# A change to a kernel

A Trainium2 kernel in raw Bass. Each change is traced through the code before it is run; then its result is given, and at the end why.

## The inputs

From the reference program:

~~~python
D_MODEL = 1024
BATCH = 1
SEQ = 512
DEPTH = 2
CHUNK = 64
HEAD_DIM = 64
A_HEADS = 8
A_LEFT_CHUNKS = 8
A_BAND = (A_LEFT_CHUNKS + 1) * CHUNK
REL_CLIP = 128
A_WIDTH = A_HEADS * HEAD_DIM
B_HEADS = 8
B_KV_HEADS = 2
B_WINDOW = 128
B_LEFT_CHUNKS = B_WINDOW // CHUNK - 1
B_BAND = (B_LEFT_CHUNKS + 1) * CHUNK
B_WIDTH = B_HEADS * HEAD_DIM
B_KV_WIDTH = B_KV_HEADS * HEAD_DIM
N_BRANCHES = 2
IN_COLS = 3 * A_WIDTH + B_WIDTH + 2 * B_KV_WIDTH + N_BRANCHES * D_MODEL
D_FF = 2816
N_EXPERTS = 8
TOP_K = 2
D_FF_EXPERT = 1408
N_DENSE = (DEPTH + 1) // 2
N_MOE = DEPTH // 2
EPS = 1e-6
NEG_INF = -1e30
kernel_name = "hybrid_chunk_relpos_swa_sink_moe"
_drawn_inputs = setup_inputs
def setup_inputs(seed: int = 0) -> dict:
    key = jax.random.key(seed)
    ks = jax.random.split(key, 20)
    def nrm(k, shape, scale):
        return jax.random.normal(k, shape, jnp.float32) * scale
    return {
        "x": nrm(ks[0], (BATCH, SEQ, D_MODEL), 1.0),
        "norm_mix": 1.0 + nrm(ks[1], (DEPTH, D_MODEL), 0.05),
        "w_in": nrm(ks[2], (DEPTH, D_MODEL, IN_COLS), D_MODEL ** -0.5),
        "b_gate": nrm(ks[3], (DEPTH, N_BRANCHES * D_MODEL), 0.1),
        "rel_bias": nrm(ks[4], (DEPTH, A_HEADS, 2 * REL_CLIP + 1), 0.1),
        "sinks": nrm(ks[5], (DEPTH, B_HEADS), 0.5),
        "w_branch_a": nrm(ks[6], (DEPTH, A_WIDTH, D_MODEL), A_WIDTH ** -0.5),
        "w_branch_b": nrm(ks[7], (DEPTH, B_WIDTH, D_MODEL), B_WIDTH ** -0.5),
        "w_out": nrm(ks[8], (DEPTH, D_MODEL, D_MODEL), D_MODEL ** -0.5),
        "norm_ffn": 1.0 + nrm(ks[9], (DEPTH, D_MODEL), 0.05),
        "ffn_w_gate": nrm(ks[10], (N_DENSE, D_MODEL, D_FF), D_MODEL ** -0.5),
        "ffn_w_up": nrm(ks[11], (N_DENSE, D_MODEL, D_FF), D_MODEL ** -0.5),
        "ffn_w_down": nrm(ks[12], (N_DENSE, D_FF, D_MODEL), D_FF ** -0.5),
        "w_router": nrm(ks[13], (N_MOE, D_MODEL, N_EXPERTS), D_MODEL ** -0.5),
        "moe_w_gate": nrm(ks[14], (N_MOE, N_EXPERTS, D_MODEL, D_FF_EXPERT), D_MODEL ** -0.5),
        "moe_w_up": nrm(ks[15], (N_MOE, N_EXPERTS, D_MODEL, D_FF_EXPERT), D_MODEL ** -0.5),
        "moe_w_down": nrm(ks[16], (N_MOE, N_EXPERTS, D_FF_EXPERT, D_MODEL), D_FF_EXPERT ** -0.5),
        "norm_final": 1.0 + nrm(ks[17], (D_MODEL,), 0.05),
    }
def setup_inputs(seed=0):
    import zlib
    import numpy as np
    out = dict(_drawn_inputs(seed))
    spreads = {}
    factors = {'b_gate': 3.989, 'rel_bias': 2.921, 'sinks': 3.804}
    for name, (base, spread) in spreads.items():
        noise = np.random.default_rng([zlib.crc32(name.encode()), seed]).standard_normal(out[name].shape)
        drawn = base * np.exp(spread * noise) if base else spread * noise
        out[name] = __import__('jax').numpy.asarray(drawn.astype(out[name].dtype))
    for name, factor in factors.items():
        out[name] = (out[name] * factor).astype(out[name].dtype)
    return out
~~~

## The kernel

This version passes the check below. Parts that the changes do not touch are left out, as marked.

~~~python
from contextlib import ExitStack
import concourse.bass as bass
from concourse import mybir
F32 = mybir.dt.float32
F32R = mybir.dt.float32r
BF16 = mybir.dt.bfloat16
U32 = mybir.dt.uint32
I32 = mybir.dt.int32
ALU = mybir.AluOpType
ACT = mybir.ActivationFunctionType
AX = mybir.AxisListType
P = 128
D = 1024
T = 512
DEPTH = 2
KD = D // P
TT = T // P
HEADS = 8
HD = 64
D_FF = 2816
KF = D_FF // P
EPS = 1e-6
SCALE = HD ** -0.5
MASKED = -1e30
UNIT = 8 * P
RAW = 4
SPL = 2
N_PROJ, N_V, N_GATE, N_BR, N_OUT = 13, 5, 16, 8, 8
U_V = N_PROJ
U_GATE = U_V + N_V
U_BR = U_GATE + N_GATE
U_OUT = U_BR + N_BR
N_MIX = U_OUT + N_OUT
N_GU = 2 * KF
DOWN_TILES = (8, 8, 6)
N_DOWN = 3 * KD
N_FFN = N_GU + N_DOWN
MIX_START = (0, N_MIX + N_FFN)
FFN_START = N_MIX
STEPS = 2 * HEADS * TT
# ... lines 41 to 55 left out
def build_kernel(nc, xT, g_mix, w_in, b_gate, rel_ext, sinks, w_a, w_b, w_out, g_ffn, w_gu, w_down, w_router,
                 moe_gu, moe_down, g_ffn_row, g_final_row, out):
    ctx = ExitStack()
    with ctx:
        def sb(name, shape, dt=F32, where=ctx):
            return where.enter_context(nc.sbuf_tensor(name, shape, dt))
        def sem(name):
            return ctx.enter_context(nc.semaphore(name))
# ... lines 64 to 72 left out
        rinv = sb("rinv", [P, 2 * DEPTH, TT])
        gains = sb("gains", [P, 2 * DEPTH, KD])
# ... lines 75 to 82 left out
        attn = ExitStack()
# ... lines 84 to 87 left out
        merged = sb("merged", [P, N_GATE, T], F32R, merged_place)
        merged_place.close()
        k_hi = sb("k_hi", [P, HEADS, T], F32R, attn)
        k_lo = sb("k_lo", [P, HEADS, T], F32R, attn)
        kb_hi = sb("kb_hi", [P, 2, T], F32R, attn)
        kb_lo = sb("kb_lo", [P, 2, T], F32R, attn)
        q_both = sb("q_both", [P, 2 * HEADS, T], F32R, attn)
        v_both = sb("v_both", [P, TT, 2 * N_V, P], F32R, attn)
        probs = sb("probs", [P, 2, T], F32, attn)
        pT_hi = sb("pT_hi", [P, PT_BLOCKS, P], F32R, attn)
        pT_lo = sb("pT_lo", [P, PT_BLOCKS, P], F32R, attn)
        bias = norm[:, 0:2 * P]
# ... lines 100 to 106 stand in the diff
        nfar = sb("nfar", [P, DEPTH, HEADS], F32, attn)
        bg = sb("bg", [P, DEPTH, N_GATE], F32, attn)
        stat = sb("stat", [P, 6, 4], F32, attn)
        attn.close()
        ffn = ExitStack()
        a_hi = sb("a_hi", [P, KF, T], F32R, ffn)
        a_lo = sb("a_lo", [P, KF, T], F32R, ffn)
        silu = sb("silu", [P, 2, T], F32, ffn)
        act = sb("act", [P, 2, T], F32, ffn)
        ffn.close()
        routed = ExitStack()
        x_rows = sb("x_rows", [P, TT, D], F32, routed)
# ... lines 119 to 126 left out
        before = sb("before", [P, P], BF16, routed)
# ... lines 128 to 143 left out
        xt_hi = sb("xt_hi", [P, KD, P], F32R, expert)
        xt_lo = sb("xt_lo", [P, KD, P], F32R, expert)
        xt_both = sb("xt_both", [P, KD, P], F32R, expert)
        m_silu = sb("m_silu", [P, SLOTS, T], F32, expert)
        m_act = sb("m_act", [P, SLOTS, T], F32, expert)
        at_hi = sb("at_hi", [P, KFE, P], F32R, expert)
        at_lo = sb("at_lo", [P, KFE, P], F32R, expert)
        at_both = sb("at_both", [P, KFE, P], F32R, expert)
        m_other = sb("m_other", [TAIL, 2, T], F32, expert)
        y_stage = sb("y_stage", [P, SLOTS, D], F32, expert)
        expert.close()
        logits_T = y_stage[:, 0, 0:T]
        def y_of(t):
            return y_in[:, t, :, :] if t < 2 else h_rows[:, 2 * (t - 2):2 * (t - 1), :]
        h_dram = nc.dram_tensor("h_dram", [T + 1, D], F32, kind="Internal").ap()
        y_dram = nc.dram_tensor("y_dram", [2 * T, D], F32, kind="Internal").ap()
        ps = ctx.enter_context(nc.psum_tensor("ps", [P, 8, T], F32))
        S_BANK, T_BANK, O_BANK, SUM_BANK = 2, 4, 6, 7
        SQ_BANK, IDLE_BANK = 2, 6
        UNIT_BANKS, LOGIT_BANK = (0, 1, 4, 5), 6
        raw_full = [sem(f"raw_full{i}") for i in range(RAW)]
        hi_ready, lo_ready = sem("hi_ready"), sem("lo_ready")
        unit_done = sem("unit_done")
        gains_in, small_in = sem("gains_in"), sem("small_in")
        x_in = [sem(f"x_in{k}") for k in range(KD)]
        basics, consts = sem("basics"), sem("consts")
        const_step = sem("const_step")
        drained_act, drained_dve = sem("drained_act"), sem("drained_dve")
        x_updated, squared, summed = sem("x_updated"), sem("squared"), sem("summed")
        mean_ready, norm_root, rinv_ready, diag_ready, rinv_spread = (sem(n) for n in ("mean_ready", "norm_root", "rinv_ready", "diag_ready", "rinv_spread"))
        rms_ready, h_hi_ready, h_lo_ready = sem("rms_ready"), sem("h_hi_ready"), sem("h_lo_ready")
# ... lines 175 to 181 stand in the diff
        pT_ready, pT_hi_ready, pT_lo_ready, pv_done = sem("pT_ready"), sem("pT_hi_ready"), sem("pT_lo_ready"), sem("pv_done")
        y_moved, y_added, y_hi_ready, y_lo_ready = sem("y_moved"), sem("y_added"), sem("y_hi_ready"), sem("y_lo_ready")
        gated, merged32, merged_hi, merged_lo = sem("gated"), sem("merged32"), sem("merged_hi"), sem("merged_lo")
        silu_ready, act_ready, a_hi_ready, a_lo_ready = sem("silu_ready"), sem("act_ready"), sem("a_hi_ready"), sem("a_lo_ready")
        out_sent = sem("out_sent")
        m_full = [sem(f"m_full{i}") for i in range(M_RAW)]
        m_hi_ready, m_lo_ready, m_done = sem("m_hi_ready"), sem("m_lo_ready"), sem("m_done")
        ident_ready, rows_turned, rows_copied = sem("ident_ready"), sem("rows_turned"), sem("rows_copied")
        logits_ready, logits_turned = sem("logits_ready"), sem("logits_turned")
        gap_ready, gap_exp = sem("gap_ready"), sem("gap_exp")
        route_consts, route_step, picks_ready, ranks_ready = sem("route_consts"), sem("route_step"), sem("picks_ready"), sem("ranks_ready")
        places_ready, lists_summed, lists_ready, counts_ready = sem("places_ready"), sem("lists_summed"), sem("lists_ready"), sem("counts_ready")
        pool_step = sem("pool_step")
        rows_in = sem("rows_in")
        zero_row_sent, h_row_sent = sem("zero_row_sent"), sem("h_row_sent")
        xg_in = [sem("xg_in0"), sem("xg_in1")]
        xt_turned, xt_hi_ready, xt_lo_ready = sem("xt_turned"), sem("xt_hi_ready"), sem("xt_lo_ready")
        m_silu_ready, m_act_ready = sem("m_silu_ready"), sem("m_act_ready")
        at_turned, at_hi_ready, at_lo_ready = sem("at_turned"), sem("at_hi_ready"), sem("at_lo_ready")
        y_copied = sem("y_copied")
        tail_clear, tail_moved, tail_summed, tail_up = sem("tail_clear"), sem("tail_moved"), sem("tail_summed"), sem("tail_up")
        y_sent = [sem("y_sent0"), sem("y_sent1")]
        stage_free = sem("stage_free")
        moe_done = sem("moe_done")
        y_back = [sem(f"y_back{t}") for t in range(TT)]
        mixed, mix_step, sq_ready, root_ready, inv_ready, scaled, pool_out, dve_out = sem("mixed"), sem("mix_step"), sem("sq_ready"), sem("root_ready"), sem("inv_ready"), sem("scaled"), sem("pool_out"), sem("dve_out")
        N_SMALL = 5
        def expert_units():
            for c, nb in enumerate(CHUNKS):
                for what in ("gate", "up"):
                    for j in range(4):
                        yield what, c, j, 2 * nb * P
            for f in range(KFE):
                yield "down", 0, f, D
        UNITS = list(expert_units())
        assert len(UNITS) == M_UNITS and M_UNITS % M_RAW == 0 and M_UNITS % M_SPL == 0
        CHUNK_END = {c: {w: max(u for u, x in enumerate(UNITS) if x[0] == w and x[1] == c) for w in ("gate", "up")}
                     for c in range(len(CHUNKS))}
# ... lines 220 to 234 left out
        def step(s):
            hh, qb = s // TT, s % TT
            if hh < HEADS:
                return dict(hh=hh, qb=qb, a=True, rows=HD * (hh % 2), v=hh, keys=(k_hi[:, hh, :], k_lo[:, hh, :]),
                            k0=0, nk=(qb + 1) * P)
            j, g = (hh - HEADS) // 2, hh % 2
            k0 = max(qb - 1, 0) * P
            return dict(hh=hh, qb=qb, a=False, rows=HD * g, v=HEADS + g, head=j + 4 * g, keys=(kb_hi[:, g, :], kb_lo[:, g, :]),
                        k0=k0, nk=(qb + 1) * P - k0)
        def own_blocks(s):
            st = step(s)
            nb, q = st["nk"] // P, s % 2
            if st["qb"] < 2:
                return slice(q, q + 7 * (nb - 1) + 1, 7)
            b = 2 + 2 * (st["k0"] // P - (0 if st["a"] else 1)) + q
# ... lines 250 to 258 left out
        def gain_of(j):
            return j // 2 + DEPTH * (j % 2)
# ... lines 261 to 272 left out
        def halves(u):
            own, other = (slice(0, HD), slice(HD, P)), (slice(HD, P), slice(0, HD))
# ... lines 275 to 283 left out
        def _(sp):
            def load(n, src):
                if n >= RAW:
                    sp.wait_ge(lo_ready, n - RAW + 1)
                sp.dma_start(raw[:, n % RAW, 0:src.shape[1]], src).then_inc(raw_full[n % RAW], 16)
            def expert_unit(e, u):
# ... lines 290 to 292 left out
                sp.dma_start(m_raw[:, u % M_RAW, 0:cols], src[bass.ds(e, 1), row, :, :].rearrange("e p c -> p (e c)")
                             ).then_inc(m_full[u % M_RAW], 16)
            def load_x(k):
                sp.dma_start(xs[:, k, :], xT[:, k, :]).then_inc(x_in[k], 16)
            sp.dma_start(gains[:, 0:DEPTH, :], g_mix).then_inc(gains_in, 16)
# ... lines 298 to 300 left out
            load(1, w_in[0, 1])
            for k in range(2, KD):
                load_x(k)
            load(2, w_in[0, 2])
            load(3, w_in[0, 3])
            sp.dma_start(bg[:], b_gate).then_inc(small_in, 16)
            for layer in range(DEPTH):
                sp.dma_start(sink[:, layer, :], bass.AP(tensor=sinks.tensor, offset=layer * HEADS, ap=[[0, P], [1, HEADS]])).then_inc(small_in, 16)
                sp.dma_start(far[:, layer, :], bass.AP(tensor=rel_ext.tensor, offset=layer * HEADS * 384,
                                                       ap=[[0, P], [384, HEADS]]), allow_slow_non_contiguous=True).then_inc(small_in, 16)
            for layer in range(DEPTH):
                n = MIX_START[layer]
                for u in range(0 if layer else RAW, U_BR):
                    load(n + u, w_in[layer, u])
                    if n + u == RAW:
                        sp.dma_start(gains[:, DEPTH:2 * DEPTH, :], g_ffn).then_inc(gains_in, 16)
                for j, (which, i) in enumerate(BRANCHES):
                    load(n + U_BR + j, (w_a, w_b)[which][layer, i])
                for u in range(N_OUT):
                    load(n + U_OUT + u, w_out[layer, u])
                    if layer == DEPTH - 1 and u >= 3:
                        if u == 3:
                            sp.wait_ge(unit_done, n + U_OUT)
                        for v in FIRST_LOADS[u - 3]:
                            expert_unit(0, v)
                if layer == 0:
                    for u in range(N_GU):
                        load(FFN_START + u, w_gu[u])
# ... lines 329 to 332 left out
            def weights(first, sections):
                with sp.Fori(0, sections) as i:
                    own, following = i % EXPERTS, (i + 1) % EXPERTS
                    for u in range(M_UNITS):
                        sp.wait_ge(m_lo_ready, i * M_UNITS + (first * M_UNITS + u + 1))
                        expert_unit(own if u + M_RAW < M_UNITS else following, u + M_RAW)
            for t in range(TT):
                sp.wait_ge(rows_copied, t + 1)
                sp.dma_start(h_dram[t * P:(t + 1) * P, :], h_rows[:, t, :]).then_inc(h_row_sent, 16)
            for sl in range(SLOTS):
                sp.wait_ge(xg_in[sl], 16)
            weights(0, N_SEC)
            sp.dma_start(gf_row[:], bass.AP(tensor=g_final_row.tensor, offset=0, ap=[[0, P], [1, D]])).then_inc(rows_in, 16)
            sp.wait_ge(counts_ready, 1)
            with sp.If(sp.value_load(most[0:1, 0:1], min_val=0, max_val=T) > CAP):
                weights(N_SEC, MORE_SEC)
            sp.wait_ge(moe_done, 1)
            for t in range(TT):
                sp.dma_start(y_of(t), y_dram[2 * t * P:2 * (t + 1) * P, :].rearrange("(p c) d -> p c d", c=2)
                             ).then_inc(y_back[t], 16)
            for t in range(TT):
                if t < 2:
                    sp.wait_ge(pool_out, t + 1)
                else:
                    sp.wait_ge(dve_out, t - 1)
                sp.dma_start(out[t * P:(t + 1) * P, :], x_rows[:, t, :]).then_inc(out_sent, 16)
            sp.wait_ge(out_sent, 16 * TT)
        @block.gpsimd
        def _(pool):
            pool.memset(idle[:], 0.0)
            pool.memset(eps[:], EPS).then_inc(basics, 1)
            pool.memset(ident[:], 0.0).then_inc(const_step, 1)
            pool.memset(ones[:], 1.0)
            pool.memset(mean_of[:], 1.0 / D).then_inc(basics, 1)
            pool.wait_ge(const_step, 1)
# ... lines 368 to 386 stand in the diff
                    pool.wait_ge(drained_dve, layer * N_PROJ + u + 1)
                    for own, hi, lo, other in halves(u):
                        pool.dma_start(hi[other, :], hi[own, :]).then_inc(k_doubled, 16)
                        pool.dma_start(lo[other, :], lo[own, :]).then_inc(k_doubled, 16)
            def after_step(layer, s):
                pool.wait_ge(probs_ready, layer * STEPS + min(s, STEPS - 1) + 1)
            def gate_lo(layer, g, half):
                n = MIX_START[layer] + U_GATE + g + 2
                c0, c1 = half * UNIT // 2, (half + 1) * UNIT // 2
                hi, lo = split_of(n, c0, c1)
                if half == 0:
                    pool.wait_ge(hi_ready, n + 1)
                    pool.wait_ge(lo_ready, n)
                ins = pool.tensor_tensor(lo, raw[:, n % RAW, c0:c1], hi.bitcast(F32), ALU.subtract)
                if half == 1:
                    ins.then_inc(lo_ready, 1)
# ... lines 403 to 421 stand in the diff
                pool.tensor_copy(bias_t[:, H % 2, T:T + 1], sink[:, layer, head:head + 1]).then_inc(bias_ready, 1)
                pool.wait_ge(bias_ready, H + 1)
            def head_hi(layer, hh):
                H = layer * 2 * HEADS + hh
                r = step(4 * hh)["rows"]
                pool.wait_ge(y_added, H + 1)
                pool.tensor_copy(y_tiles(hh)[0][r:r + HD, :], y_sum[r:r + HD, :]).then_inc(y_hi_ready, 1)
                pool.wait_ge(y_hi_ready, H + 1)
            def head_lo(layer, hh):
                H = layer * 2 * HEADS + hh
                r = step(4 * hh)["rows"]
                y_hi, y_lo = y_tiles(hh)
                pool.tensor_tensor(y_lo[r:r + HD, :], y_sum[r:r + HD, :], y_hi[r:r + HD, :].bitcast(F32),
                                   ALU.subtract).then_inc(y_lo_ready, 1)
                pool.wait_ge(y_lo_ready, H + 1)
            for layer in range(DEPTH):
# ... lines 438 to 465 left out
            pool.wait_ge(bias_masked, DEPTH * HEADS)
# ... lines 467 to 469 left out
            one(pool.affine_select(out=before[:], in_=before[:], compare_op=ALU.is_gt, fill=0.0, base=0,
                                   pattern=[[1, P]], channel_multiplier=-1))
            one(pool.iota(rt[:, 0, :, :], [[0, TT], [-1, EXPERTS]], base=EXPERTS, channel_multiplier=0,
                          allow_small_or_imprecise_dtypes=True))
            one(pool.iota(rt[:, 1, :, :], [[0, TT], [SLOTS, EXPERTS]], base=0, channel_multiplier=0,
                          allow_small_or_imprecise_dtypes=True))
            for c in range(2):
                mine = slice(c * TT, (c + 1) * TT)
                one(pool.iota(entry[:, mine, 0], [[P, TT]], base=-PAD_H, channel_multiplier=1, allow_small_or_imprecise_dtypes=True))
                one(pool.iota(entry[:, mine, 1], [[2 * P, TT]], base=c - PAD_Y, channel_multiplier=2, allow_small_or_imprecise_dtypes=True))
            one(pool.iota(numbers[:], [[1, P]], base=0, channel_multiplier=0, allow_small_or_imprecise_dtypes=True))
# ... lines 481 to 498 left out
            def gather(p, second_round=False):
                for sl in range(SLOTS):
                    def rows_in_slot(n):
                        pool.indirect_dma_start(
                            out=xg[0:n, sl, :], out_offset=None, in_=h_dram,
                            in_offset=bass.IndirectOffsetOnAxis(ap=lists[0:n, SLOTS * p + sl, 0:1], axis=0)).then_inc(xg_in[sl], 16)
# ... lines 505 to 508 left out
            def moves(first, sections):
                for p in range(first, first + sections):
# ... lines 511 to 518 left out
                    for sl in range(SLOTS):
                        pool.wait_ge(y_copied, SLOTS * p + SLOTS + sl + 1)
                        where_used(p, sl, first > 0, lambda n: pool.indirect_dma_start(
                            out=y_dram, out_offset=bass.IndirectOffsetOnAxis(ap=lists[0:n, SLOTS * p + sl, 1:2], axis=0),
# ... lines 523 to 540 left out
        def _(act_):
# ... lines 542 to 545 left out
                    A.wait_ge(unit_done, n - SPL + 1)
                A.activation(split_of(n, 0, cols)[0], raw[:, n % RAW, 0:cols], ACT.Copy).then_inc(hi_ready, 1)
            def square(i, k):
                if i < KD:
                    A.wait_ge(x_in[k], 16)
                else:
                    A.wait_ge(x_updated, i - KD + 1)
                if i >= 2:
                    A.wait_ge(summed, i - 1)
                A.activation(ps[:, SQ_BANK + i % 2, :], xs[:, k, :], ACT.Square).then_inc(squared, 1)
            def warm_root():
                A.activation(warm[:], eps[:], ACT.Sqrt)
# ... lines 558 to 567 stand in the diff
                A.wait_ge(rows_turned, q + 1)
                rows = ps[:, x_bank(q):x_bank(q) + 2, :].rearrange("p b c -> p (b c)")
                if q < TT:
                    A.activation(h_rows[:, t, :], rows, ACT.Copy, scale=rinv[:, 3, t:t + 1]).then_inc(rows_copied, 1)
                else:
                    A.activation(x_rows[:, t, :], rows, ACT.Copy).then_inc(rows_copied, 1)
            def expert_hi(full, u):
                A.wait_ge(m_full[u % M_RAW], full)
                cols = UNITS[u % M_UNITS][3]
                A.activation(m_hi[:, u % M_SPL, 0:cols], m_raw[:, u % M_RAW, 0:cols], ACT.Copy).then_inc(m_hi_ready, 1)
            def h_split_hi(i):
                j, k = i // KD, i % KD
# ... lines 580 to 606 left out
            for layer in range(DEPTH):
# ... lines 608 to 625 left out
                        A.activation(hi[own, :], ps[own, unit_bank(u), :], ACT.Copy,
                                     scale=SCALE if 4 <= u < 12 else 1.0).then_inc(kq_hi_ready, 1)
                def v_copy(u):
                    i = layer * N_V + u
                    A.wait_ge(vT_turned, i + 1)
                    A.activation(v_both[:, :, 2 * u:2 * (u + 1), 0:HD],
                                 ps[:, T_BANK + i % 2, :].rearrange("p (t h c) -> p t h c", h=2, c=HD),
                                 ACT.Copy).then_inc(v_hi_ready, 1)
                for u in range(N_V - 1):
                    n = n0 + U_V + u
                    A.wait_ge(unit_done, n + 1)
                    split_hi(n + 2)
# ... lines 638 to 645 stand in the diff
                v_copy(N_V - 1)
                for tick in range(STEPS + 6):
                    if 2 <= tick < STEPS + 2:
# ... lines 649 to 655 stand in the diff
                                     ps[:, T_BANK + s % 2, 0:st["nk"]].rearrange("p (b c) -> p b c", c=P),
                                     ACT.Copy).then_inc(pT_hi_ready, 1)
                    if tick < STEPS:
                        s, st = layer * STEPS + tick, step(tick)
                        A.wait_ge(nmax_ready, s + 1)
                        c = s % 4
                        if st["a"]:
                            A.activation(probs[:, s % 2, 0:st["nk"]], ps[:, S_BANK + s % 2, 0:st["nk"]], ACT.Exp, scale=-1.0,
                                         bias=stat[:, 1, c:c + 1], accum_out=stat[:, 2, c:c + 1]).then_inc(exp_ready, 1)
                        else:
                            A.activation(probs[:, s % 2, 0:st["nk"] + 1], probs[:, s % 2, 0:st["nk"] + 1], ACT.Exp, scale=-1.0,
                                         bias=stat[:, 1, c:c + 1], accum_out=stat[:, 2, c:c + 1]).then_inc(exp_ready, 1)
# ... lines 668 to 672 left out
                    if (tick - 6) in GATES_AT:
                        g = GATES_AT[tick - 6]
                        A.wait_ge(gate_scaled, layer * N_GATE + g + 1)
                        A.activation(gates[:, g, :], gates[:, g, :], ACT.Tanh, scale=0.5,
                                     bias=bg[:, layer, g:g + 1]).then_inc(drained_act, 1)
                    if tick >= 8 and tick % 4 == 0:
                        hh = (tick - 8) // 4
                        H = layer * 2 * HEADS + hh
                        st = step(4 * hh)
                        r = st["rows"]
                        A.wait_ge(pv_done, 2 * (H + 1))
                        A.activation(y_other[r:r + HD, :], ps[HD - r:P - r, O_BANK + hh % 2, :], ACT.Copy).then_inc(y_moved, 1)
                n = n0 + U_BR
                H, r = (layer + 1) * 2 * HEADS - 1, step(4 * (2 * HEADS - 1))["rows"]
                A.wait_ge(y_hi_ready, H)
                A.wait_ge(y_added, H + 1)
                A.activation(y_tiles(2 * HEADS - 1)[0][r:r + HD, :], y_sum[r:r + HD, :], ACT.Copy).then_inc(y_hi_ready, 1)
# ... lines 690 to 698 left out
                for u in range(N_OUT):
# ... lines 700 to 705 left out
                    if layer == DEPTH - 1 and 2 <= u < 2 + M_SPL:
# ... lines 707 to 753 left out
            def passes(first, sections, always_both):
                with nc.Fori(0, sections, engines=[A.engine], head_slot={A.engine: LOOP_SLOT}) as i:
                    def pass_of(slots):
# ... lines 757 to 759 left out
                        for u in range(M_UNITS):
# ... lines 761 to 786 left out
                            if u in TURN_X:
                                turned_x(i * 4 + 4 * (first + 1), TURN_X.index(u))
# ... lines 789 to 799 left out
                    else:
                        with A.If(A.value_load(counts[0:1, bass.ds(i, 1)], min_val=0, max_val=T) > P):
# ... lines 802 to 809 left out
            for t in range(TT):
# ... lines 811 to 813 left out
                A.activation(r1[:, 9, t:t + 1], r1[:, 8, t:t + 1], ACT.Sqrt, scale=1.0 / D, bias=eps[:, 0:1]).then_inc(root_ready, 1)
# ... lines 815 to 818 left out
        def _(V):
# ... lines 820 to 843 left out
                                       in1=h_hi[:, k, :].bitcast(F32), op0=ALU.mult, op1=ALU.subtract).then_inc(h_lo_ready, 1)
            def rms(j):
                V.wait_ge(norm_root, j + 1)
                V.reciprocal(rinv[:, j, :], root_[:]).then_inc(rinv_ready, 1)
                if j < 3:
                    V.wait_ge(rinv_ready, j + 1)
                    V.tensor_tensor(norm[:].rearrange("p (t c) -> p t c", c=P), ident[:].unsqueeze(1).to_broadcast([P, TT, P]),
                                    rinv[:, j, :].unsqueeze(2).to_broadcast([P, TT, P]), ALU.mult).then_inc(diag_ready, 1)
            def scaled(out, bank):
                return V.tensor_tensor(out, ps[:, bank, :], rms_inv[:], ALU.mult)
            def small_consts():
# ... lines 855 to 864 stand in the diff
            for k in range(2, KD):
                h_split_lo(k)
            sum_squares(0, 0)
            sum_squares(1, 1)
            split_lo(2)
            for k in range(2, KD):
                sum_squares(k, k)
            split_lo(3)
            for layer in range(DEPTH):
                n0 = MIX_START[layer]
                norm_i = 2 * layer
# ... lines 876 to 898 left out
                def v_lo(u):
                    i = layer * N_V + u
                    V.wait_ge(v_hi_ready, i + 1)
                    lo_of(v_both[:, :, 2 * u:2 * (u + 1), HD:P],
                          ps[:, T_BANK + i % 2, :].rearrange("p (t h c) -> p t h c", h=2, c=HD),
                          v_both[:, :, 2 * u:2 * (u + 1), 0:HD]).then_inc(v_lo_ready, 1)
                for u in range(N_V):
                    i = layer * N_V + u
# ... lines 907 to 910 left out
                    if u < N_V - 1:
# ... lines 912 to 914 left out
                for tick in range(STEPS + 6):
                    if tick < STEPS:
                        s, st = layer * STEPS + tick, step(tick)
                        c, nk, sc = s % 4, st["nk"], ps[:, S_BANK + s % 2, :]
                        V.wait_ge(scores_ready, s + 1)
                        H = layer * 2 * HEADS + st["hh"]
                        if st["qb"] == 0:
                            V.wait_ge(bias_ready, H + 1)
                        if st["a"]:
                            V.tensor_tensor_reduce(out=sc[:, 0:nk], in0=sc[:, 0:nk], in1=bias_t[:, H % 2, T - nk:T], scale=-1.0,
                                                   scalar=-MASKED, op0=ALU.add, op1=ALU.min,
                                                   accum_out=stat[:, 1, c:c + 1]).then_inc(nmax_ready, 1)
                        else:
# ... lines 928 to 931 left out
                            V.tensor_tensor_reduce(out=probs[:, s % 2, 0:nk + 1], in0=sc[:, 2 * P - nk:2 * P + 1],
                                                   in1=bias_t[:, H % 2, T - nk:T + 1], scale=-1.0, scalar=-MASKED,
                                                   op0=ALU.add, op1=ALU.min, accum_out=stat[:, 1, c:c + 1]).then_inc(nmax_ready, 1)
                    if tick == 1:
                        v_lo(N_V - 1)
                    if 1 <= tick < STEPS + 1:
                        s, st = layer * STEPS + tick - 1, step(tick - 1)
                        c, nk, t = s % 4, st["nk"], probs[:, s % 2, :]
# ... lines 940 to 945 left out
                    if 2 <= tick < STEPS + 2:
                        s, st = layer * STEPS + tick - 2, step(tick - 2)
                        nk = st["nk"]
                        V.wait_ge(pT_hi_ready, s + 1)
                        mine = own_blocks(tick - 2)
                        lo_of(pT_lo[:, mine, :], ps[:, T_BANK + s % 2, 0:nk].rearrange("p (b c) -> p b c", c=P),
# ... lines 952 to 957 left out
                    if tick >= 9 and tick % 4 == 1:
                        hh = (tick - 9) // 4
                        H = layer * 2 * HEADS + hh
                        st = step(4 * hh)
                        r = st["rows"]
                        V.wait_ge(y_moved, H + 1)
                        if hh >= 2:
                            V.wait_ge(y_lo_ready, H - 1)
                        V.tensor_tensor(y_sum[r:r + HD, :], ps[r:r + HD, O_BANK + hh % 2, :], y_other[r:r + HD, :],
                                        ALU.add).then_inc(y_added, 1)
                n = n0 + U_BR
                H, r = (layer + 1) * 2 * HEADS - 1, step(4 * (2 * HEADS - 1))["rows"]
                y_hi, y_lo = y_tiles(2 * HEADS - 1)
                V.wait_ge(y_hi_ready, H + 1)
                V.wait_ge(y_lo_ready, H)
                lo_of(y_lo[r:r + HD, :], y_sum[r:r + HD, :], y_hi[r:r + HD, :]).then_inc(y_lo_ready, 1)
# ... lines 974 to 993 left out
                for j, (which, i) in enumerate(BRANCHES):
# ... lines 995 to 998 left out
                    if i == 0:
                        V.wait_ge(drained_act, N_GATE * (layer + 1))
                        V.wait_ge(y_lo_ready, H + 1)
# ... lines 1002 to 1009 left out
                for u in range(N_OUT):
# ... lines 1011 to 1014 left out
                    V.tensor_tensor(xs[:, u, :], xs[:, u, :], ps[:, T_BANK + n % 2, :], ALU.add).then_inc(x_updated, 1)
                    sum_squares((norm_i + 1) * KD + u, u)
                    h_split_lo((norm_i + 1) * KD + u)
                    if layer == DEPTH - 1 and 2 <= u < 2 + M_SPL:
# ... lines 1019 to 1122 left out
            def passes(first, sections, always_both):
                with nc.Fori(0, sections, engines=[V.engine], head_slot={V.engine: LOOP_SLOT}) as i:
                    def pass_of(slots):
                        moves0 = T_MOVES * first
                        for u in range(M_UNITS):
# ... lines 1128 to 1157 left out
                            if u in TURN_X:
                                turned_x(i * 4 + 4 * (first + 1), TURN_X.index(u))
# ... lines 1160 to 1169 left out
                    else:
                        with V.If(V.value_load(counts[0:1, bass.ds(i, 1)], min_val=0, max_val=T) > P):
# ... lines 1172 to 1194 left out
        def _(E):
            def unit_ready(n):
                E.wait_ge(lo_ready, n + 1)
            def tile_products(n, i, bank, hi, lo, first, final):
                wh, wl = split_of(n, i * P, (i + 1) * P)
                E.matmul(ps[:, bank, :], wh, hi, start=first, stop=False)
                E.matmul(ps[:, bank, :], wh, lo, start=False, stop=False)
                return E.matmul(ps[:, bank, :], wl, hi, start=False, stop=final)
# ... lines 1203 to 1227 left out
            def h_part(n, bank, k, j=None):
                if j is not None:
                    E.wait_ge(h_lo_ready, j * KD + k + 1)
                return tile_products(n, k, bank, h_hi[:, k, :], h_lo[:, k, :], k == 0, k == KD - 1)
            def x_unit(n, bank):
                unit_ready(n)
                for k in range(KD):
                    mm = h_part(n, bank, k)
# ... lines 1236 to 1250 left out
            def turn_v(layer, u):
                i = layer * N_V + u
# ... lines 1253 to 1255 left out
                for t in range(TT):
                    tr = E.transpose(ps[:, T_BANK + i % 2, t * P:(t + 1) * P], probs[:, i % 2, t * P:(t + 1) * P], ident[:])
                tr.then_inc(vT_turned, 1)
            def first_product(u, k):
                (wh, wl), bank = split_of(u, k * P, (k + 1) * P), unit_bank(u)
# ... lines 1261 to 1263 left out
                E.matmul(ps[:, bank, :], wh, h_hi[:, k, :], start=k == 0, stop=False)
                E.wait_ge(h_lo_ready, k + 1)
                E.matmul(ps[:, bank, :], wh, h_lo[:, k, :], start=False, stop=False)
                if k == 0:
                    E.wait_ge(lo_ready, u + 1)
                mm = E.matmul(ps[:, bank, :], wl, h_hi[:, k, :], start=False, stop=k == KD - 1)
# ... lines 1270 to 1273 left out
            for layer in range(DEPTH):
# ... lines 1275 to 1285 left out
                    mm.then_inc(unit_done, 1)
                    unit_ready(n0 + 3)
                    for k in range(KD):
                        if k == 1:
                            spread_rinv(0)
                        mm = h_part(n0 + 3, unit_bank(3), k)
                    mm.then_inc(unit_done, 1)
                else:
                    first_units(n0, norm_i, (unit_bank(0), unit_bank(1)), 2 * KD)
                    x_unit(n0 + 2, unit_bank(2))
                for u in range(3 if layer else 4, N_PROJ):
# ... lines 1297 to 1315 stand in the diff
                E.wait_ge(drained_dve, dve0 + N_PROJ)
                E.wait_ge(k_doubled, 16 * 4 * len(K_UNITS) * (layer + 1))
                def branch_tile(j, which, i, mm_, k):
                    y_hi, y_lo = y_tiles(2 * (4 * which + k))
                    return tile_products(n0 + U_BR + j, 4 * mm_ + k, branch_banks(i)[which] + mm_, y_hi, y_lo, k == 0, k == 3)
                def first_branch(part, half):
                    mm_, k = part // 2, 2 * (part % 2) + half
                    if part == 0 and half == 0:
                        unit_ready(n0 + U_BR)
                        E.wait_ge(y_lo_ready, layer * 2 * HEADS + HEADS)
                    if k == 0:
# ... lines 1327 to 1330 left out
                for tick in range(STEPS + 4):
                    def gate_part(half):
                        g = tick // 4
                        n = n0 + U_GATE + g
                        if tick % 4 == 0 and half == 0:
                            unit_ready(n)
                            if g < 2:
                                E.wait_ge(vT_scaled, layer * N_V + N_V - 1 + g)
                            else:
                                E.wait_ge(gate_scaled, layer * N_GATE + g - 1)
                        k = 2 * (tick % 4) + half
                        mm = tile_products(n, k, n % 2, h_hi[:, k, :], h_lo[:, k, :], k == 0, k == KD - 1)
                        if k == KD - 1:
                            mm.then_inc(unit_done, 1)
                    if 2 <= tick < STEPS + 2:
                        s, st = layer * STEPS + tick - 2, step(tick - 2)
                        E.wait_ge(probs_ready, s + 1)
                        if tick == 2:
# ... lines 1349 to 1356 stand in the diff
                    if tick < STEPS:
                        s, st = layer * STEPS + tick, step(tick)
                        k0, nk, qb = st["k0"], st["nk"], st["qb"]
                        if tick >= 2 and not step(tick - 2)["a"]:
                            E.wait_ge(nmax_ready, s - 1)
                        elif s >= 2:
                            E.wait_ge(exp_ready, s - 1)
                        out = ps[:, S_BANK + s % 2, 0:nk] if st["a"] else ps[:, S_BANK + s % 2, 2 * P - nk:2 * P]
                        q = q_both[:, st["hh"], qb * P:(qb + 1) * P]
                        hi, lo = st["keys"]
                        E.matmul(out, q, hi[:, k0:k0 + nk], start=True, stop=False)
# ... lines 1368 to 1371 left out
                    if 4 <= tick:
# ... lines 1373 to 1381 left out
                        for j, (kt, b, q, nq) in enumerate(products):
                            if (j >= len(products) // 2) == (half == 1):
                                out = ps[:, O_BANK + hh % 2, q * P:(q + nq) * P]
# ... lines 1385 to 1393 left out
                    if tick == 0:
                        turn_v(layer, N_V - 1)
# ... lines 1396 to 1409 left out
                def out_tiles(u, k0, k1):
                    n = n0 + U_OUT + u
                    unit_ready(n)
                    for k in range(k0, k1):
                        if k >= KD - 2 and u == 0:
                            E.wait_ge(merged_lo, layer * KD + k + 1)
                        mm = tile_products(n, k, T_BANK + n % 2, merged[:, 2 * k, :], merged[:, 2 * k + 1, :], k == 0, k == KD - 1)
# ... lines 1417 to 1492 left out
            def passes(first, sections, always_both):
                with E.Fori(0, sections) as i:
                    def pass_of(slots):
# ... lines 1496 to 1515 left out
                        for u, (what, c, j, cols) in enumerate(UNITS):
# ... lines 1517 to 1530 left out
                            else:
# ... lines 1532 to 1548 left out
                                if u in TURN_X:
                                    if u == TURN_X[0]:
                                        E.wait_ge(m_silu_ready, i * 6 + (6 * first + SLOTS + 2 * len(CHUNKS)))
                                    turn_rows(i * 4 + 4 * (first + 1), TURN_X.index(u), i * 16 + 16 * (first + 2))
                    if always_both:
                        pass_of(SLOTS)
                    else:
                        with E.If(E.value_load(counts[0:1, bass.ds(i, 1)], min_val=0, max_val=T) > P):
# ... lines 1557 to 1562 left out
def host_layout(i):
# ... lines 1564 to 1566 left out
    A, Bw = 512, 512
# ... lines 1568 to 1572 left out
    order = np.concatenate([cols(o[1], 512), cols(o[0], 512), o[3] + cb, cols(o[4], 128), cols(o[2], 512), cols(o[5], 128), gate_cols])
# ... lines 1574 to 1590 left out
    return dict(
        xT=f(x.T.reshape(8, 128, 512).transpose(1, 0, 2)),
        g_mix=f(pk(i["norm_mix"])), w_in=both(lambda w: units(w[:, order], 8, 1), w_in), b_gate=f(bgt),
        rel_ext=f(ext), sinks=f(np.asarray(i["sinks"])),
# ... lines 1595 to 1603 left out
def kernel(**inputs):
# ... lines 1605 to 1610 left out
    ap = {n: nc.dram_tensor(n, a.shape, _mybir.dt.from_np(a.dtype), kind="ExternalInput").ap() for n, a in arrays.items()}
    out = nc.dram_tensor("out", _OUT, F32, kind="ExternalOutput").ap()
# ... lines 1613 to 1616 left out
~~~

## The check

Each version is built for the chip and then run in the instruction-level simulator with its race detector on. The run must end, and the outputs must be finite and agree with the reference within bounds. A version can fail by a data race, a semaphore race, a deadlock, NaN or inf, wrong values, a read of memory that it has not written, or a refusal by the build. The simulator fills memory that was never written with NaN and refuses most reads of bytes that still belong to an earlier tile. The race detector takes semaphore waits and drains, with what follows from them, as order. Queue order serves between TensorE's matmuls and transposes, except in the row-tile case below; on another engine it does not order a compute instruction's write after an earlier compute instruction's read, whatever the distance. It also counts as data races, when nothing orders them, two engines on one PSUM bank and 32-partition quadrant, reads included; two matmuls from different row tiles of one tiling mode into one bank and quadrant; and two Pool instructions in which different Q7 cores both read or both write the same 16 partitions, the cores being counted from each operand's start partition. A wait on an engine's compute instruction covers its earlier compute instructions. Most reads of SBUF or PSUM bytes last written under another tensor's name are refused, padding included.

## Change 1, to the kernel above

~~~diff
--- before.py
+++ after.py
@@ -100,7 +100,6 @@
         bias_t = sb("bias_t", [P, 2, T + 1], F32, attn)
         y_other = sb("y_other", [P, T], F32, attn)
         y_sum = sb("y_sum", [P, T], F32, attn)
-        flip = sb("flip", [P, P], F32, attn)
         alibi = sb("alibi", [P, 2 * P], F32, attn)
         far = sb("far", [P, DEPTH, HEADS], F32, attn)
         sink = sb("sink", [P, DEPTH, HEADS], F32, attn)
@@ -175,7 +174,7 @@
         kq_scaled, kq_hi_ready = sem("kq_scaled"), sem("kq_hi_ready")
         gate_scaled, ffn_scaled, up_scaled = sem("gate_scaled"), sem("ffn_scaled"), sem("up_scaled")
         vT_scaled, vT_turned, v_hi_ready, v_lo_ready = sem("vT_scaled"), sem("vT_turned"), sem("v_hi_ready"), sem("v_lo_ready")
-        bias_in, bias_masked, bias_turned, bias_ready = sem("bias_in"), sem("bias_masked"), sem("bias_turned"), sem("bias_ready")
+        bias_in, bias_masked, bias_ready = sem("bias_in"), sem("bias_masked"), sem("bias_ready")
         k_doubled = sem("k_doubled")
         scores_ready, nmax_ready = sem("scores_ready"), sem("nmax_ready")
         exp_ready, rcp_ready, probs_ready, sink_column = sem("exp_ready"), sem("rcp_ready"), sem("probs_ready"), sem("sink_column")
@@ -368,19 +367,15 @@
             pool.affine_select(out=ident[:], in_=ident[:], compare_op=ALU.not_equal, fill=1.0, base=0,
                                pattern=[[-1, P]], channel_multiplier=1).then_inc(basics, 1)
             pool.memset(bias_t[:, :, 0:2 * P], 0.0)
-            pool.memset(flip[:], 0.0).then_inc(const_step, 1)
-            pool.wait_ge(const_step, 2)
-            pool.affine_select(out=flip[:], in_=flip[:], compare_op=ALU.not_equal, fill=1.0, base=1 - P,
-                               pattern=[[1, P]], channel_multiplier=1).then_inc(consts, 1)
             pool.iota(alibi[:], [[-1, 2 * P]], base=P, channel_multiplier=1,
                       allow_small_or_imprecise_dtypes=True).then_inc(const_step, 1)
+            pool.wait_ge(const_step, 2)
+            pool.memset(alibi[HD:P, 0:2 * HD], -MASKED).then_inc(const_step, 1)
             pool.wait_ge(const_step, 3)
-            pool.memset(alibi[HD:P, 0:2 * HD], -MASKED).then_inc(const_step, 1)
+            pool.memset(alibi[0:HD, 0:HD], -MASKED).then_inc(const_step, 1)
             pool.wait_ge(const_step, 4)
-            pool.memset(alibi[0:HD, 0:HD], -MASKED).then_inc(const_step, 1)
+            pool.memset(alibi[0:HD, 3 * HD:4 * HD], -MASKED).then_inc(const_step, 1)
             pool.wait_ge(const_step, 5)
-            pool.memset(alibi[0:HD, 3 * HD:4 * HD], -MASKED).then_inc(const_step, 1)
-            pool.wait_ge(const_step, 6)
             pool.sem_inc(consts, 1)
             def double_keys(layer):
                 for u in K_UNITS:
@@ -403,19 +398,19 @@
                     pool.wait_ge(lo_ready, n + 1)
             def bias_rows(i):
                 if i % HEADS:
-                    pool.wait_ge(bias_turned, i)
+                    pool.wait_ge(bias_ready, i // HEADS * 2 * HEADS + i % HEADS)
                 else:
                     pool.wait_ge(rinv_spread, 2 * (i // HEADS) + 1)
-                pool.dma_start(bias[:], bass.AP(tensor=rel_ext.tensor, offset=i * 384, ap=[[1, P], [1, 2 * P]])).then_inc(bias_in, 16)
+                pool.dma_start(bias[:], bass.AP(tensor=rel_ext.tensor, offset=i * 384 + P - 1, ap=[[-1, P], [1, 2 * P]])).then_inc(bias_in, 16)
             def bias_mask(i):
                 pool.wait_ge(bias_in, 16 * (i + 1))
-                pool.memset(bias[HD:P, 3 * HD:4 * HD], MASKED).then_inc(bias_masked, 1)
+                pool.memset(bias[0:HD, 3 * HD:4 * HD], MASKED).then_inc(bias_masked, 1)
                 pool.wait_ge(bias_masked, i + 1)
             def distance_tile(layer, hh):
                 H = layer * 2 * HEADS + hh
                 head = step(TT * hh)["head"]
                 if hh == HEADS:
-                    pool.wait_ge(consts, 4)
+                    pool.wait_ge(consts, 3)
                 pool.wait_ge(nmax_ready, TT * (H - 1))
                 pool.tensor_scalar(bias_t[:, H % 2, 2 * P:T], alibi[:], -2.0 ** -(head + 1), None, ALU.mult)
                 pool.wait_ge(bias_ready, H)
@@ -558,10 +553,10 @@
             def root(j):
                 A.wait_ge(mean_ready, j + 1)
                 A.activation(root_[:], ps[:, SUM_BANK, 0:TT], ACT.Sqrt, bias=eps[:, 0:1]).then_inc(norm_root, 1)
-            def bias_tile(H, bank):
+            def bias_tile(H):
                 layer, hh = H // (2 * HEADS), H % (2 * HEADS)
-                A.wait_ge(bias_turned, layer * HEADS + hh + 1)
-                A.activation(bias_t[:, H % 2, 2 * P:T], ps[:, bank, 2 * P:], ACT.Identity,
+                A.wait_ge(bias_masked, layer * HEADS + hh + 1)
+                A.activation(bias_t[:, H % 2, 2 * P:T], bias, ACT.Identity,
                              bias=nfar[:, layer, hh:hh + 1]).then_inc(bias_ready, 1)
             def rows_copy(q):
                 t = q % TT
@@ -638,8 +633,8 @@
                     if u >= 1:
                         v_copy(u - 1)
                 if layer == 0:
-                    A.wait_ge(consts, 4)
-                bias_tile(layer * 2 * HEADS, O_BANK)
+                    A.wait_ge(consts, 3)
+                bias_tile(layer * 2 * HEADS)
                 A.activation(warm[:], eps[:], ACT.Exp)
                 v_copy(N_V - 2)
                 split_hi(n0 + U_GATE + 1)
@@ -649,7 +644,7 @@
                         s, st = layer * STEPS + tick - 2, step(tick - 2)
                         A.wait_ge(pT_ready, s + 1)
                         if st["qb"] == 0 and st["hh"] < HEADS - 1:
-                            bias_tile(layer * 2 * HEADS + st["hh"] + 1, T_BANK + s % 2)
+                            bias_tile(layer * 2 * HEADS + st["hh"] + 1)
                         if s >= 4:
                             A.wait_ge(pv_done, s // 2 - 1)
                         A.activation(pT_hi[:, own_blocks(tick - 2), :],
@@ -855,10 +850,10 @@
                 V.wait_ge(small_in, 16 * N_SMALL)
                 V.tensor_scalar(bg[:], bg[:], 0.5, None, ALU.mult)
                 V.tensor_scalar(nfar[:], far[:], -1.0, None, ALU.mult).then_inc(consts, 1)
-                V.wait_ge(consts, 3)
+                V.wait_ge(consts, 2)
                 V.scalar_tensor_tensor(out=alibi[:], in0=alibi[:], scalar=-1.0, in1=alibi[:], op0=ALU.mult,
                                        op1=ALU.max).then_inc(consts, 1)
-                V.wait_ge(consts, 4)
+                V.wait_ge(consts, 3)
             for k in range(2):
                 h_split_lo(k)
                 split_lo(k)
@@ -1297,19 +1292,12 @@
                     if u >= 4:
                         E.wait_ge(drained_dve, dve0 + u - 3)
                     x_unit(n0 + u, unit_bank(u))
-                def turn_bias(hh, bank):
-                    i = layer * HEADS + hh
-                    E.wait_ge(bias_masked, i + 1)
-                    E.matmul(ps[:, bank, 2 * P:], flip[:], bias, start=True, stop=True).then_inc(bias_turned, 1)
                 for u in range(N_V):
                     n = n0 + U_V + u
                     if u < 2:
                         E.wait_ge(drained_dve, dve0 + (10, 13)[u])
                     else:
                         E.wait_ge(vT_scaled, layer * N_V + u - 1)
-                    if u == N_V - 1:
-                        E.wait_ge(consts, 4)
-                        turn_bias(0, O_BANK)
                     x_unit(n, unit_bank(U_V + u))
                     if u >= 1:
                         turn_v(layer, u - 1)
@@ -1349,8 +1337,6 @@
                             E.wait_ge(v_lo_ready, (layer + 1) * N_V)
                         if s >= 2:
                             E.wait_ge(pT_lo_ready, s - 1)
-                        if st["qb"] == 0 and st["hh"] < HEADS - 1:
-                            turn_bias(st["hh"] + 1, T_BANK + s % 2)
                         for b in range(st["nk"] // P):
                             tr = E.transpose(ps[:, T_BANK + s % 2, b * P:(b + 1) * P], probs[:, s % 2, b * P:(b + 1) * P], ident[:])
                         tr.then_inc(pT_ready, 1)
~~~

### Trace

1. Hunks in order.
 - Allocation: `flip` (512 bytes per partition) goes, so `alibi`, `far`, `sink`, `nfar`, `bg` and `stat` move down.
 - Semaphores: `bias_turned` goes.
 - Pool constants: the `flip` memset and select go; `const_step` is renumbered and `consts` loses one increment.
 - `bias_rows`: waits on `bias_ready`; the DRAM pattern becomes offset +127, step -1. `bias_mask` fills partitions 0:64 in place of 64:128. `distance_tile` waits `consts` 3.
 - ScalarE `bias_tile`: waits `bias_masked`, reads SBUF `bias` instead of PSUM. Two call sites lose the bank; `consts` 3.
 - VectorE: `consts` 2, then 3.
 - TensorE: `turn_bias`, its two calls and the `consts` wait go.

2. Values. Old: `bias[p',c] = ext[384i + p' + c]`. `flip` is 1 where p + c = 127, so the matmul gave `out[p,c] = ext[384i + 127 - p + c]`. The new pattern reads `384i + 127 - p + c` directly. For i=0 the indices run from 0 (p=127, c=0) to 382 (p=0, c=255). For i=15 the top is 5760+382 = 6142, below 16·384 = 6144, and the bottom is 5760. The same elements are read as before, in bounds at both ends.

3. Mask. Old rows 64:128 of `bias`, columns 192:256, became rows 63..0 after the flip. New rows 0:64, same columns. The values match, and `MASKED` is then added to `nfar` exactly as before.

4. Is a descending DRAM partition step legal? The destination steps its partitions upward; only the DRAM source descends, and each row is a contiguous 1 KiB run. The Trainium skill does not say that a DMA source step must be positive. The transfer goes from Pool, whose descriptors are written in software. This remains the one builder question; no printed line refuses it.

5. `const_step`: ident memset makes 1, iota 2, then the three `alibi` memsets 3, 4, 5. The waits 1, 2, 3, 4, 5 each follow the matching increment on the same queue, so overlapping `alibi` writes stay ordered. The `bias_t` memset precedes the iota, and the wait at 2 covers earlier Pool work.

6. `consts`: Pool's `sem_inc` gives one, VectorE's `nfar` one, VectorE's `alibi` one; total 3. VectorE's wait at 2 can be met only by Pool's and its own first, since the third comes afterwards. ScalarE and Pool at 3 need all. A wait in an unprinted line cannot be judged. The zero columns 0:256 of `bias_t` reach VectorE through its wait at 2.

7. Could the next DMA overwrite `bias` while ScalarE reads it? `bias_ready` is incremented by ScalarE for heads 0-7 and by Pool for heads 8-15 of each layer. For i=1 the wait is 1: head 0's activation. For i=7 it is 7, head 6. For i=9 it is 1·16+1 = 17, head 0 of layer 1. Pool itself waits `bias_ready` H+1 after each of its copies, and `distance_tile` waits for H first, so the count is not ambiguous. The read ends before the write.

8. For i=8 the wait is `rinv_spread` 3, with no direct tie to head 7's ScalarE read. Between them VectorE rewrites `norm` in `rms(1)` and `rms(2)`. `rms(1)` waits `norm_root` 2, incremented by ScalarE's `root(1)`, issued after head 7's `bias_tile`; a wait on that instruction covers the earlier ones. `rinv_spread` 3 follows `rms(2)` through the diagonal. Thus the chain covers both VectorE's writes in `rms(1)` and `rms(2)` and the new DMA.

9. Is the data ready at ScalarE's read? `bias_masked` i+1 is incremented by the memset, which follows `bias_in` 16(i+1), so it covers the DMA as well. `norm` was an operand beside the F32 `flip`; reading it from SBUF in an ACTIVATE with an SBUF bias pointer and SBUF output is an allowed form.

10. Does `bias_tile` overwrite a slot of `bias_t` that VectorE still reads? Head hh+1 uses the slot of hh-1, last read at step 4hh-1. ScalarE has waited `pT_ready` for s=4hh, which TensorE issues after `probs_ready` 4hh+1. ScalarE has itself also passed `nmax_ready` for that step while issuing its exponentials (tick order), and VectorE's reduction at 4hh-1 precedes. Covered without `bias_turned`.

11. Deadlock at the start: Pool at `bias_rows(1)` waits for `bias_tile(0)`. ScalarE reaches it after the first four V units, needing `unit_done`, `vT_turned`, `consts` 3 and `bias_masked` 1. These come from TensorE, VectorE and Pool work already issued; the Pool-made gate splits start at unit U_GATE+2, and ScalarE has split only through U_GATE here.

12. A middle trip: `bias_tile(3)` runs at ScalarE tick 10 (s=8), once `pT_ready` 9 is there, and needs `bias_masked` 4. Pool's `bias_rows(3)` needs `bias_ready` 3, given at tick 6. Before, TensorE blocked at tick 10 ahead of its transposes on the same count; then ScalarE too would stop in tick 10. So `probs_ready` can advance as far as before. Pool's exact call order is in left-out lines, but the new dependency is not later by a tick. The last, head 7, runs at tick 26 with the same spacing. Layer 1 repeats with 16 added to the `bias_ready` counts.

13. Removed TensorE waits. `consts` 4 guarded `flip`; `ident` was already used by `turn_v(layer, 0)` earlier in that loop. `bias_masked` guarded only `bias`. With ScalarE no longer reading O_BANK or T_BANK for the bias, bank conflicts only shrink. The transposes for qb=0 write block 0, and readers take `0:nk`, so the vanished columns 256:512 are not read there.

14. Layout: would the 512-byte shift put lasting tensors under `a_hi`..`act`? Those take 2·45056 + 8192 = 98304 bytes. The attention tensors through `probs` take 32768+8192+32768+20480+4096 = 98304, so everything from `pT_hi` on lies beyond if both stacks start together. The moved tensors are behind `y_sum`, still beyond. Which routed tensors overlie them is in left-out lines; that leaves a small risk with `stat` and `bg` late in layer 1.

15. Forecast: values, bounds and counts agree. The riskiest new access is ScalarE's direct read of `bias` against the next DMA; the `bias_ready` wait in `bias_rows` closes it, and `norm_root` closes the layer boundary. The residue is the negative DRAM step and unseen aliasing, so a pass is expected.

Verdict before the run: it passes the check (chance of passing: 87 in 100).

### Result

The version was refused by the build.

~~~text
ValueError: I-1062: neuron-cc cannot compile the DMA traced at kernel.py:404. Its source access pattern on rel_ext is [[-1, 128], [1, 256]] ([step, count] in elements, after Bass reshaped it to match the other side), starting at element 127. Dim 0 has a step of -1, and only a later dim may step backwards through DRAM. Issue one DMA for each step of dim 0, or copy in forward order and reorder afterwards (a matmul with a flipped identity reverses the partitions of finite values).
  line 1601, in kernel: r = _run(nc, [arrays], core_ids=[0])
~~~

## Trying a fix

The message refuses the DMA in `bias_rows`. Its source pattern on `rel_ext` is [[-1, 128], [1, 256]] from element 127, so dim 0 steps backwards through DRAM. That is `offset=i * 384 + P - 1, ap=[[-1, P], [1, 2 * P]]` at i = 0, a line change 1 introduced; the step is the same at every i. Step 4 left this question open. The destination's partitions must be dim 0, so a direct load of the reversed rows cannot move the backward step later. The repair must keep `flip` out of the kernel and still supply row p from ext[384i + 127 - p]. A DRAM to DRAM copy can put the 16 heads first: dim 0 steps by 384 and dim 1 by -1. `bias_rows` then loads plain forward tiles after that copy completes.

~~~diff
--- before.py
+++ after.py
@@ -155,4 +155,5 @@
         def y_of(t):
             return y_in[:, t, :, :] if t < 2 else h_rows[:, 2 * (t - 2):2 * (t - 1), :]
+        bias_dram = nc.dram_tensor("bias_dram", [DEPTH * HEADS, P, 2 * P], F32, kind="Internal").ap()
         h_dram = nc.dram_tensor("h_dram", [T + 1, D], F32, kind="Internal").ap()
         y_dram = nc.dram_tensor("y_dram", [2 * T, D], F32, kind="Internal").ap()
@@ -175,5 +176,5 @@
         gate_scaled, ffn_scaled, up_scaled = sem("gate_scaled"), sem("ffn_scaled"), sem("up_scaled")
         vT_scaled, vT_turned, v_hi_ready, v_lo_ready = sem("vT_scaled"), sem("vT_turned"), sem("v_hi_ready"), sem("v_lo_ready")
-        bias_in, bias_masked, bias_ready = sem("bias_in"), sem("bias_masked"), sem("bias_ready")
+        bias_laid, bias_in, bias_masked, bias_ready = sem("bias_laid"), sem("bias_in"), sem("bias_masked"), sem("bias_ready")
         k_doubled = sem("k_doubled")
         scores_ready, nmax_ready = sem("scores_ready"), sem("nmax_ready")
@@ -303,4 +304,6 @@
             load(2, w_in[0, 2])
             load(3, w_in[0, 3])
+            sp.dma_start(bias_dram[:, :, :], bass.AP(tensor=rel_ext.tensor, offset=P - 1,
+                                                     ap=[[384, DEPTH * HEADS], [-1, P], [1, 2 * P]])).then_inc(bias_laid, 16)
             sp.dma_start(bg[:], b_gate).then_inc(small_in, 16)
             for layer in range(DEPTH):
@@ -402,5 +405,7 @@
                 else:
                     pool.wait_ge(rinv_spread, 2 * (i // HEADS) + 1)
-                pool.dma_start(bias[:], bass.AP(tensor=rel_ext.tensor, offset=i * 384 + P - 1, ap=[[-1, P], [1, 2 * P]])).then_inc(bias_in, 16)
+                if i == 0:
+                    pool.wait_ge(bias_laid, 16)
+                pool.dma_start(bias[:], bias_dram[i, :, :]).then_inc(bias_in, 16)
             def bias_mask(i):
                 pool.wait_ge(bias_in, 16 * (i + 1))
~~~

Dim 0 of the new source steps by +384 and only dim 1 steps backwards, which the message permits. Its indices run from 0 to 6142 of 6144. The single wait at `bias_laid` 16 orders all later Pool loads after the copy, and the semaphore replaces the removed `bias_turned`. Each of 16 engines gets about 128 one-KiB rows. The remaining risks are how the builder reshapes a three-dim copy, and aliasing or ordering in left-out lines that the refusal hid. Chance of passing: 80 in 100.

The patched version passed the check.

The run confirms that the build accepts the 16-head copy and that the change's ordering and values pass; it was not run on a chip. The fault is cured, with `flip` and `turn_bias` still gone. Given up are the load straight from `rel_ext` and 2 MiB of internal DRAM, and the first load now waits for the copy of all 16 heads, layer 1's included. No other printed DRAM pattern has a negative step.

## Why change 1 failed

The deciding rule is the message's own: only a later dim may step backwards through DRAM, in the pattern as Bass has reshaped it to match the other side. The element arithmetic of the change was right. The kernel before it was protected by `ap=[[1, P], [1, 2 * P]]`, a forward read, and reversed the partitions on TensorE with `flip`. For a load that reads what another DMA wrote, the Trainium skill's DMA page asks for a wait on that DMA's completion semaphore; `bias_laid` at 16 is the copy's full count.

The trace in hindsight. Step 4 asked the right question, "Is a descending DRAM partition step legal?", and then let it go: "This remains the one builder question; no printed line refuses it." The absence of a rule was taken as leave. The upward destination, the 1 KiB runs and Pool's software descriptors, which that step listed, have no bearing on the sign of the source's dim 0.

The printed code could not state the rule, but it showed the risk. The old pattern moved forward, and the kernel paid for `flip`, the semaphore `bias_turned` and a matmul for each of heads 0 to 7 in each layer only to reverse partitions. The negative step in dim 0 was the new operand form on which the removal of that machinery rested. Step 15 reduced it to a "residue", wrongly ranked ScalarE's direct read of `bias` as the riskiest new access, and forecast a pass.

The arithmetic of steps 2 and 3 recounts correctly and stays valid for the patched version, which reads the same elements through `bias_dram`. The refused version never ran, so its own result says nothing of the order argued in steps 7 to 10. The patched version keeps those lines and passed, which supports them, the `bias_ready` wait before each load but a layer's first included.

To carry over. When a change gives a DMA a negative step through DRAM, look at which dim carries it after the pattern is matched to the other side: this build refuses it in dim 0 and accepted it here in the middle dim, ahead of a contiguous last dim. A DRAM to DRAM copy with a forward dim, such as the heads, outermost may step backwards in a middle dim, ahead of a contiguous last dim, and leaves rows that a forward load can read.
